# A change to a kernel

A Trainium2 kernel in Tile. Each change is traced through the code before it is run; then its result is given, and at the end why.

## The inputs

From the reference program:

~~~python
D_MODEL = 1024
BATCH = 1
SEQ = 256
DEPTH = 2
GRID_W = 64
CTX_LEN = 256
N_MIXERS = 2
N_ATTN_LAYERS = (DEPTH + N_MIXERS - 1) // N_MIXERS
N_RET_LAYERS = DEPTH // N_MIXERS
HEAD_DIM = 64
N_HEADS = D_MODEL // HEAD_DIM
N_KV_HEADS = N_HEADS // 4
GQA_GROUP = N_HEADS // N_KV_HEADS
WINDOW = 128
ATTN_BLOCK = 128
ATTN_PROJ = (N_HEADS + 2 * N_KV_HEADS) * HEAD_DIM
RET_HEADS = D_MODEL // 256
RET_QK_DIM = D_MODEL // RET_HEADS
RET_V_DIM = 2 * D_MODEL // RET_HEADS
RET_VWIDTH = 2 * D_MODEL
RET_CHUNK = 128
RET_PROJ = 2 * D_MODEL + 2 * RET_VWIDTH
D_FF = -(-8 * D_MODEL // (3 * 256)) * 256
ROPE_BASE = 10000.0
EPS = 1e-6
NEG_INF = -1e30
CHUNK = 64
WIN_CHUNKS = WINDOW // CHUNK
BAND = (WIN_CHUNKS + 1) * CHUNK
ATTN_WIDTH = D_MODEL // 2
N_Q_HEADS = ATTN_WIDTH // HEAD_DIM
N_KV_HEADS_2 = N_Q_HEADS // 4
KV_WIDTH = N_KV_HEADS_2 * HEAD_DIM
LRU_WIDTH = D_MODEL
LRU_BLOCKS = 16
LRU_BLOCK = LRU_WIDTH // LRU_BLOCKS
CONV_WIDTH = 4
LRU_C = 8.0
N_MEM = 256
def setup_inputs(seed=0):
    out = dict(first_inputs(seed))
    for name, value in second_inputs(seed + 1).items():
        if name != "x":
            out[name + "_2"] = value
    return out
def setup_inputs(seed=0):
    import zlib
    import numpy as np
    out = dict(_drawn_inputs(seed))
    spreads = {}
    factors = {'norm1_g': 6.348,
     'norm2_g': 5.336,
     'attn_q_norm': 8.0,
     'attn_k_norm': 8.0,
     'attn_sink': 8.0,
     'ret_gn_g': 8.0,
     'gate_bias_2': 3.754,
     'attn_sinks_2': 200.0,
     'lru_ba_2': 64.0,
     'lru_bx_2': 200.0,
     'mem_norm_2': 8.0,
     'ffn1_norm_2': 8.0,
     'w_attn_out_2': 12.498,
     'conv_w_2': 7.709,
     'conv_b_2': 64.0,
     'lru_wa_2': 8.0,
     'lru_wx_2': 24.435,
     'lru_lambda_2': 8.0,
     'ffn2_norm_2': 8.0,
     'w_lru_out_2': 2.852}
    for name, (base, spread) in spreads.items():
        noise = np.random.default_rng([zlib.crc32(name.encode()), seed]).standard_normal(out[name].shape)
        drawn = base * np.exp(spread * noise) if base else spread * noise
        out[name] = jnp.asarray(drawn.astype(out[name].dtype))
    for name, factor in factors.items():
        out[name] = (out[name] * factor).astype(out[name].dtype)
    return out
~~~

## The kernel

This version passes the check below. Parts that the changes do not touch are left out, as marked.

~~~python
from contextlib import ExitStack
import numpy as np
import concourse.bass as bass
import concourse.tile as tile
from concourse import mybir
F32 = mybir.dt.float32
F32R = mybir.dt.float32r
BF16 = mybir.dt.bfloat16
AF = mybir.ActivationFunctionType
ALU = mybir.AluOpType
AX = mybir.AxisListType
PSUM = bass.MemoryType.PSUM
D = 1024
KC = 8
# ... lines 15 to 25 left out
MIX_EARLY_G = 4
# ... lines 27 to 108 left out
    row = (np.arange(n) // 64).astype(np.float32)
    col = (np.arange(n) % 64).astype(np.float32)
    return row[:, None] * inv, col[:, None] * inv
def _const_tables():
    c = {}
    c["ident"] = np.eye(128, dtype=np.float32)
    ar, ac = _rope_ang(T, 64)
    d = np.arange(128) % 64
    ang = np.where((d < 32)[:, None], ar.T[d % 16], ac.T[d % 16])
    c["cos0"] = np.cos(ang).astype(np.float32)
    c["sin0"] = np.sin(ang).astype(np.float32)
    rot = np.zeros((128, 128), np.float32)
    for b in range(0, 128, 32):
        for j in range(16):
            rot[b + 16 + j, b + j] = -1.0
            rot[b + j, b + 16 + j] = 1.0
    c["rot"] = rot
    sel = np.zeros((128, 8, 32), np.float32)
    for ch in range(8):
        sel[:64, ch, 2 * ch] = 1.0
        sel[64:, ch, 2 * ch + 1] = 1.0
    c["sel"] = sel.reshape(128, 256)
    r = np.arange(128)
    m0 = np.where(r[None, :] <= r[:, None], 0.0, NEG)
    m1 = np.where(r[None, :] >= r[:, None], 0.0, NEG)
    c["wmask"] = np.concatenate([m0, m1], 1).astype(np.float32)
    ar, ac = _rope_ang(T, 256)
    ang = np.concatenate([ar.T, ac.T], 0)
    c["cos1"] = np.cos(ang).astype(np.float32)
    c["sin1"] = np.sin(ang).astype(np.float32)
    n = np.arange(T)
    c["rdist"] = np.concatenate([n[None, :] - r[:, None], n[None, :] - r[:, None] - 128], 1).astype(np.float32)
    w0 = np.where((r[None, :] // 64) <= (r[:, None] // 64), -np.abs(r[:, None] - r[None, :]).astype(np.float64), NEG)
    q1 = r + 128
    kc, qc = n[None, :] // 64, q1[:, None] // 64
    w1 = np.where((kc <= qc) & (kc >= qc - 2), -np.abs(q1[:, None] - n[None, :]).astype(np.float64), NEG)
    c["alibi"] = np.concatenate([w0, w1], 1).astype(np.float32)
    return c
CONST = _const_tables()
CONST_COMMON = ["ident"]
CONST_A = ["cos0", "sin0", "rot", "sel", "wmask"]
CONST_R = ["cos1", "sin1", "rdist"]
CONST_M = ["alibi"]
def _const_pack(names):
    return np.ascontiguousarray(np.concatenate([CONST[n] for n in names], 1))
def _const_at(names):
    at, o = {}, 0
    for n in names:
        at[n] = (o, CONST[n].shape[1])
        o += CONST[n].shape[1]
    return at, o
# ... lines 160 to 166 stand in the diff
    for m in range(8):
        if m >= MIX_EARLY_G:
            for b in range(3):
                o.append(("w_in", [(k, g0 + 8 * b + m) for k in range(KC)]))
        o.append(("w_attn_out", [(k, m) for k in range(4)]))
        o.append(("w_mem_out", [(k, m) for k in range(4)]))
        o.append(("w_lru_out", [(k, m) for k in range(8)]))
    o.append(("w_out", _order_proj(KC, G_OUT)))
    return o
def _prepare(inp):
    f = {k: np.asarray(v) for k, v in inp.items()}
    a = {}
    def fm(x):
        return np.ascontiguousarray(x.T.reshape(KC, 128, T).transpose(1, 0, 2)).reshape(128, KC * T)
    a["xT"] = fm(f["x"][0])
    a["cT"] = fm(f["ctx"][0])
    a["memT"] = fm(f["mem_2"][0])
    aw = f["ada_w"].reshape(2, 8, 128, 3, 16, 4, 32).transpose(0, 3, 1, 2, 5, 4, 6)
    a["ada"] = np.ascontiguousarray(aw).reshape(48, 128, 2048)
    qkv = f["attn_w_qkv"][0]
    wq = _cols_by_heads(qkv[:, :1024], HP, 64)
    wkv = qkv[:, 1024:]
    a["qkv"] = _tiles([
        (np.ascontiguousarray(wkv[:, :256]), _order_proj(KC, G_QKV_K)),
        (wq, _order_proj(KC, G_PAIR8)),
        (np.ascontiguousarray(wkv[:, 256:]), _order_proj(KC, G_QKV_K)),
    ])
    wo = f["attn_w_o"][0].reshape(16, 64, D)[HP].reshape(D, D)
    a["wo"] = _tiles([(wo, _order_proj(KC, G_WO))])
    w_in, w_out = f["ffn_w_in"], f["ffn_w_out"]
    a["ffn0"] = _tiles([
        (w_in[0], _order_ffn(G_FFN_H[0])), (w_out[0], [(k, m) for m in range(8) for k in range(11)]),
        (w_in[0], _order_ffn(G_FFN_H[1])), (w_out[0], [(k + 11, m) for k, m in _order_proj(11, G_DOWN_XC)]),
    ])
    down = [(k, m) for m in range(8) for k in range(NF)]
    a["ffn1"] = _tiles([(w_in[1], _order_ffn(G_FFN)), (w_out[1], down)])
    rw = f["ret_w_qkvg"][0]
    perm = np.concatenate([np.arange(0, 64), np.arange(128, 192), np.arange(64, 128), np.arange(192, 256)])
    rq = np.ascontiguousarray(rw[:, :1024].reshape(D, 4, 256)[:, :, perm].reshape(D, 1024))
    rk = np.ascontiguousarray(rw[:, 1024:2048].reshape(D, 4, 256)[:, :, perm].reshape(D, 1024))
    rv = np.ascontiguousarray(rw[:, 2048:4096])
    rg = np.ascontiguousarray(rw[:, 4096:])
    parts = []
    for h in range(4):
        parts.append((rq, _order_proj(KC, [[2 * h, 2 * h + 1]])))
        parts.append((rk, _order_proj(KC, [[2 * h, 2 * h + 1]])))
        parts.append((rv, _order_proj(KC, [[4 * h, 4 * h + 1], [4 * h + 2, 4 * h + 3]])))
        parts.append((rg, _order_proj(KC, [[4 * h, 4 * h + 1], [4 * h + 2, 4 * h + 3]])))
    a["ret"] = _tiles(parts)
    a["reto"] = _tiles([(f["ret_w_o"][0], _order_proj(16, G_RET_OUT))])
    for l in range(2):
# ... lines 218 to 266 left out
class _Kernel:
# ... lines 268 to 273 left out
    def split(self, hi, lo, src):
        self.nc.scalar.copy(hi, src)
        self.nc.vector.tensor_tensor(out=lo, in0=src, in1=hi.bitcast(F32), op=ALU.subtract)
    def mm3(self, ps, w, x, start, stop):
        nc = self.nc
        nc.tensor.matmul(ps, lhsT=w[0], rhs=x[0], start=start, stop=False)
        nc.tensor.matmul(ps, lhsT=w[0], rhs=x[1], start=False, stop=False)
        nc.tensor.matmul(ps, lhsT=w[1], rhs=x[0], start=False, stop=stop)
# ... lines 282 to 317 left out
    def rstd_steps(self, acc, inv_n, out):
        rs = self.rstd_rs(acc, inv_n)
        yield
        out.append(self.rstd_bc(rs))
        yield
# ... lines 323 to 327 left out
    def run(self):
        tc, nc, A = self.tc, self.nc, self.A
        with ExitStack() as es:
# ... lines 331 to 335 left out
            self.p_hl = P("hl", 4)
# ... lines 337 to 352 left out
            self.hh = base.tile([128, KC, 512], F32R, name="hh")
            self.hl = base.tile([128, KC, 512], F32R, name="hl_")
            self.kvd = [self.p_dram.tile([128, 2048], F32, name=f"kvd{l}") for l in range(2)]
            with ExitStack() as e1:
                self.p_b1 = e1.enter_context(tc.tile_pool(name="b1", bufs=1))
# ... lines 358 to 363 left out
    def ada_steps(self, l, groups, pool=None):
        nc = self.nc
        for g in groups:
            ps = self.pp()
            for k in range(KC):
# ... lines 369 to 374 left out
                if k < KC - 1:
                    yield
            self.ada_done(l, g, ps, 2)
            yield
    def ada_steps_v(self, l, pool):
        nc = self.nc
        for g in range(3):
            n = 2 if g == 0 else 1
            acc = [pool.tile([128, 2048], F32, name="ada_acc", tag=f"ada_acc{s}") for s in range(n)]
            for k in range(KC):
# ... lines 385 to 395 left out
                if k < KC - 1:
                    yield
# ... lines 398 to 403 left out
            yield
# ... lines 405 to 435 left out
    def norm_mod(self, l, which, s, acc):
        rs = self.rstd_rs(acc, 1.0 / D)
        yield
# ... lines 439 to 441 left out
        for k in range(KC):
            self.modulated(k, self.hh[:, k, o], self.hl[:, k, o], src[:, k], bc, G[:, k:k + 1], sh[:, k:k + 1])
        yield
    def hx(self, k):
        return self.hh[:, k, 0:256], self.hl[:, k, 0:256]
    def hxc(self, k):
        return self.hh[:, k], self.hl[:, k]
    def proj(self, ws, groups, nk, rhs, n, evac, each=None):
        per = 512 // n
        for gi, grp in enumerate(groups):
            nb = (len(grp) + per - 1) // per
            banks = [self.pp() for _ in range(nb)]
            ps = [banks[i // per][:, n * (i % per):n * (i % per) + n] for i in range(len(grp))]
            for k in range(nk):
                x = rhs(k)
                for i in range(len(grp)):
                    first = i % per == 0
                    last = i % per == per - 1 or i == len(grp) - 1
                    self.mm3(ps[i], ws.next(), x, k == 0 and first, k == nk - 1 and last)
                if each is not None:
                    each(gi, k)
            evac(grp, ps, banks)
    def proj_xc(self, ws, grp, nk, rhs, evac):
        tiles = [[ws.next() for _ in grp] for _ in range(nk)]
        for s in range(2):
            banks = [self.pp() for _ in range((len(grp) + 1) // 2)]
            ps = [banks[i // 2][:, 256 * (i % 2):256 * (i % 2) + 256] for i in range(len(grp))]
            for k in range(nk):
                x = tuple(v[:, 256 * s:256 * s + 256] for v in rhs(k))
                for i in range(len(grp)):
                    last = i % 2 == 1 or i == len(grp) - 1
                    self.mm3(ps[i], tiles[k][i], x, k == 0 and i % 2 == 0, k == nk - 1 and last)
            evac(s, grp, ps)
    def block1(self):
        nc, A = self.nc, self.A
        b1 = self.p_b1
# ... lines 478 to 480 left out
        cact = self.cact = b1.tile([128, KC, 32], F32, name="cact")
# ... lines 482 to 484 left out
        self.units = b1.tile([128, 2, 32], F32, name="units")
# ... lines 486 to 488 left out
        self.ada = [[b1.tile([128, 48], F32, name=f"ada{l}{s}") for s in range(2)] for l in range(2)]
# ... lines 490 to 513 left out
        ws = self.stream("ffn1")
# ... lines 515 to 518 left out
    def start(self, pool):
# ... lines 520 to 525 left out
        mhl = [pool.tile([128, KC, T], F32R, name=f"m{n}") for n in "hl"]
        kv = pool.tile([128, 2048], F32, name="kv")
        mk = [self.memkv(pool, M, *mhl, kv, l) for l in range(2)]
        for _ in range(2):
            next(mk[0])
# ... lines 531 to 533 left out
        for s, src in enumerate((self.X, self.C)):
# ... lines 535 to 537 left out
            for _ in range(2):
                next(ada0)
                if s == 0:
                    next(mk[0])
        for _ in range(3):
            next(ada0)
            next(mk[1])
# ... lines 545 to 549 left out
        for k in range(KC):
            for s in range(2):
                o = slice(256 * s, 256 * s + 256)
                hi, lo, x = self.hh[:, k, o], self.hl[:, k, o], xn[:, k, o]
# ... lines 554 to 558 left out
    def memkv(self, pool, M, mh, ml, kv, l):
# ... lines 560 to 564 left out
        ws = self.stream(f"memkv_{l}", 2 if l == 0 else 1)
# ... lines 566 to 575 left out
        for grp in ([0, 1], [2, 3]):
            self.proj(ws, [grp], KC, lambda k: (mh[:, k], ml[:, k]), 256, ev, norm if grp[0] == 0 else None)
            yield
        banks = [self.pp(), self.pp()]
        for k in range(KC):
            wh, wl = ws.next(4)
# ... lines 582 to 586 left out
            if k == 3:
                yield
# ... lines 589 to 591 left out
        yield
# ... lines 593 to 604 left out
    def attention0(self, pool):
# ... lines 606 to 614 left out
        ws = self.stream("qkv")
# ... lines 616 to 622 left out
        ada_each = lambda gi, k: next(ada, None) if k % 4 == 2 else None
# ... lines 624 to 677 left out
        self.proj(ws, G_QKV_K, KC, self.hxc, 512, ev_k, ada_each)
# ... lines 679 to 688 left out
        self.proj(ws, G_PAIR8, KC, self.hxc, 512, ev_q, ada_each)
# ... lines 690 to 759 left out
        def finish(c):
# ... lines 761 to 784 left out
            self.split(self.hh[:, c], self.hl[:, c], o)
        def values():
            banks = [self.pp(), self.pp()]
            for k in range(KC):
                wh, wl = ws.next(2)
                for t in range(4):
                    ps = banks[t // 2][:, 256 * (t % 2):256 * (t % 2) + 256]
                    s = slice(128 * t, 128 * t + 128)
                    nc.tensor.matmul(ps, lhsT=self.hh[:, k, s], rhs=wh, start=k == 0 and t % 2 == 0, stop=False)
                    nc.tensor.matmul(ps, lhsT=self.hh[:, k, s], rhs=wl, start=False, stop=False)
                    nc.tensor.matmul(ps, lhsT=self.hl[:, k, s], rhs=wh, start=False, stop=k == KC - 1 and t % 2 == 1)
# ... lines 796 to 809 left out
        self.out_xc(self.stream("wo"), G_WO, KC, self.hxc, g, lambda gi, k: next(ada, None) if k % 3 == 2 else None)
# ... lines 811 to 827 left out
    def out_xc(self, ws, groups, nk, rhs, g, each=None):
# ... lines 829 to 831 left out
        self.proj(ws, groups[:-1], nk, rhs, 512, ev, each)
        self.proj_xc(ws, groups[-1], nk, rhs, ev_xc)
    def ffn0(self, pool, ada1, norm_c):
        nc = self.nc
        ws = self.stream("ffn0")
        g = [self.ada_p(0, s, 5) for s in range(2)]
        for half in range(2):
            th = pool.tile([128, 11, 512], F32R, name="th", tag="th")
            tl = pool.tile([128, 11, 512], F32R, name="tl", tag="tl")
            for grp in G_FFN_H[half]:
                if len(grp) == 2:
                    tiles = [[ws.next() for _ in range(4)] for _ in range(KC)]
                    for s in range(2):
                        banks = [self.pp() for _ in grp]
                        for k in range(KC):
                            x = tuple(v[:, 256 * s:256 * s + 256] for v in self.hxc(k))
                            for i in range(4):
                                self.mm3(banks[i // 2][:, 256 * (i % 2):256 * (i % 2) + 256], tiles[k][i], x,
                                         k == 0 and i % 2 == 0, k == KC - 1 and i % 2 == 1)
                            if s == 0 and k in (2, 4):
                                next(norm_c)
                        for i, m in enumerate(grp):
# ... lines 854 to 859 left out
                            self.split(th[:, m, o], tl[:, m, o], h)
                    continue
                banks = [[self.pp(), self.pp()] for _ in grp]
                for k in range(KC):
                    x = self.hxc(k)
                    for i in range(len(grp)):
                        for u in range(2):
                            self.mm3(banks[i][u], ws.next(), x, k == 0, k == KC - 1)
                    if k == 2:
                        next(ada1, None)
                for i, m in enumerate(grp):
# ... lines 871 to 875 left out
                    self.split(th[:, m], tl[:, m], h)
            rhs = lambda k: (th[:, k], tl[:, k])
            if half == 0:
                self.proj(ws, G_DOWN, 11, rhs, 512, self.resid2(g, False)[0],
                          lambda gi, k: next(ada1, None) if k == 4 else None)
# ... lines 881 to 884 left out
    def ffn(self, pool, ws, acc, scal, next_g):
# ... lines 886 to 891 left out
        for grp in G_FFN:
            banks = [self.pp() for _ in grp]
            for k in range(KC):
                x = self.hx(k)
                for i in range(len(grp)):
                    for u in range(2):
                        self.mm3(banks[i][:, 256 * u:256 * u + 256], ws.next(), x, k == 0 and u == 0,
                                 k == KC - 1 and u == 1)
                if norm is not None and grp is G_FFN[0] and k in (2, 4):
                    next(norm)
            for i, m in enumerate(grp):
# ... lines 903 to 911 left out
                self.split(th[:, m], tl[:, m], h)
        self.acc_x = _Acc(self, self.p_sm, "accx")
        self.proj(ws, G_DOWN, NF, lambda k: (th[:, k], tl[:, k]), 256, self.resid1(scal, next_g))
    def resid1(self, scal, next_g):
        nc = self.nc
        def ev(grp, ps, banks):
            for i, m in enumerate(grp):
                x = self.X[:, m]
                nc.vector.scalar_tensor_tensor(out=x, in0=ps[i], scalar=scal(m), in1=x, op0=ALU.mult, op1=ALU.add)
                if next_g is not None:
                    self.gained(*self.hx(m), x, next_g[:, m:m + 1])
# ... lines 923 to 944 left out
    def retention(self, pool, norm_c, ec, ez):
# ... lines 946 to 960 left out
        ws = self.stream("ret")
# ... lines 962 to 977 left out
        def queries(h, each):
            qh, ql = hd[h]["q"] = [pool.tile([128, 512], F32R, name="q" + n, tag="q" + n) for n in "hl"]
            def ev(grp, ps, banks):
# ... lines 981 to 986 left out
                self.split(qh, ql, t1)
            self.proj(ws, [[0, 1]], KC, self.hx, 256, ev, each)
        def keys(h, each):
            kh, kl = hd[h]["k"] = [pool.tile([128, 2, 512], F32R, name="k" + n, tag="k" + n) for n in "hl"]
            def ev(grp, ps, banks):
                t1, t2 = tmp(512), tmp(512)
                for i in range(2):
# ... lines 994 to 996 left out
                    self.split(kh[:, i, 256:512], kl[:, i, 256:512], ps[i][:, 256:512])
                nc.vector.tensor_sub(t1[:, 0:256], t1[:, 0:256], t2[:, 256:512])
                nc.vector.tensor_add(t1[:, 256:512], t1[:, 256:512], t2[:, 0:256])
                for i in range(2):
                    s = slice(256 * i, 256 * i + 256)
                    self.split(kh[:, i, 0:256], kl[:, i, 0:256], t1[:, s])
            self.proj(ws, [[0, 1]], KC, self.hxc, 512, ev, each)
        def values(h):
            hd[h]["v"] = []
            for half in range(2):
                vh, vl = (pool.tile([128, 4, 256], F32R, name="v" + n, tag="v" + n, bufs=2) for n in "hl")
                hd[h]["v"].append((vh, vl))
                banks = [self.pp(), self.pp()]
                for k in range(KC):
                    wh, wl = ws.next(2)
                    for tt in range(4):
                        ps = banks[tt // 2][:, 256 * (tt % 2):256 * (tt % 2) + 256]
                        s = slice(128 * tt, 128 * tt + 128)
                        nc.tensor.matmul(ps, lhsT=self.hh[:, k, s], rhs=wh, start=k == 0 and tt % 2 == 0, stop=False)
                        nc.tensor.matmul(ps, lhsT=self.hh[:, k, s], rhs=wl, start=False, stop=False)
                        nc.tensor.matmul(ps, lhsT=self.hl[:, k, s], rhs=wh, start=False,
                                         stop=k == KC - 1 and tt % 2 == 1)
                for b in range(2):
                    f = lambda v: v[:, 2 * b:2 * b + 2].rearrange("p a d -> p (a d)")
                    self.split(f(vh), f(vl), banks[b])
        def scores(h):
            (qh, ql), (kh, kl) = hd[h]["q"], hd[h]["k"]
            Ph, Pl = hd[h]["P"] = [pool.tile([128, 4, 256], F32R, name="P" + n, tag="P" + n) for n in "hl"]
            Df = hd[h]["D"].rearrange("p a q -> p (a q)")
            for kp in range(2):
                ps = self.pa()
                for j in range(2):
                    kt = 2 * kp + j
                    for d in range(2):
                        ks = slice(128 * kt, 128 * kt + 128)
                        qs = slice(256 * d, 256 * d + 256)
                        self.mm3(ps[:, 256 * j:256 * j + 256], (kh[:, d, ks], kl[:, d, ks]), (qh[:, qs], ql[:, qs]),
# ... lines 1034 to 1038 left out
                self.split(f(Ph), f(Pl), p)
        def gates(h):
# ... lines 1041 to 1043 left out
            self.proj(ws, [[0, 1], [2, 3]], KC, self.hx, 256, ev)
        def outputs(h):
# ... lines 1046 to 1048 left out
            for mp in range(2):
                ps = self.pa()
                vh, vl = hd[h]["v"][mp]
                for j in range(2):
                    for kt in range(4):
                        ds = slice(128 * j, 128 * j + 128)
                        self.mm3(ps[:, 256 * j:256 * j + 256], (vh[:, kt, ds], vl[:, kt, ds]), (Ph[:, kt], Pl[:, kt]),
# ... lines 1056 to 1060 left out
            yield
# ... lines 1062 to 1068 left out
            yield
            rs = self.rstd_rs(ac2, 1.0 / 512)
            yield
            bc = self.rstd_bc(rs)
            for m in range(4):
                i = 4 * h + m
                o = O[:, m]
                nc.vector.scalar_tensor_tensor(out=o, in0=o, scalar=self.v("gn", i), in1=bc, op0=ALU.mult, op1=ALU.mult)
                nc.vector.tensor_mul(o, o, hd[h]["g"][:, m])
                self.split(zh[:, i], zl[:, i], o)
            yield
        for h in range(4):
            if h == 0:
                decay(0)
                queries(0, lambda gi, k: next(norm_c) if k in (1, 3) else None)
                ec.close()
                pz = ez.enter_context(self.pool("retz", side="right"))
                zh, zl = (pz.tile([128, 16, 256], F32R, name="z" + n) for n in "hl")
                keys(0, None)
            else:
                queries(h, None)
                o = outputs(h - 1)
                next(o)
                decay(h)
                keys(h, lambda gi, k: next(o) if k in (2, 5, 7) else None)
            values(h)
            scores(h)
            gates(h)
        o = outputs(3)
        next(o)
        g1 = self.ada_p(1, 0, 2)
        self.acc_x = _Acc(self, self.p_sm, "accx")
        self.proj(self.stream("reto"), G_RET_OUT, 16, lambda k: (zh[:, k], zl[:, k]), 256,
                  self.resid1(lambda m: g1[:, m:m + 1], None), lambda gi, k: next(o) if gi == 0 and k in (2, 5, 7) else None)
    def block2(self):
        nc = self.nc
        for l in range(2):
            with self.pool(f"b2f1{l}") as pool:
                self.ffn(pool, self.stream(f"b2ffn1_{l}"), self.acc_x, lambda m: 0.5, self.v(f"mix_norm{l}"))
            if self.stop == f"b2f1{l}":
                return self.dump([self.X])
            with self.pool(f"b2m{l}") as pool:
                self.mix(pool, l, self.acc_x)
            if self.stop == f"b2m{l}":
                return self.dump([self.X])
            nxt = self.v("ffn1_norm1") if l == 0 else self.v("final")
            with self.pool(f"b2f2{l}") as pool:
                self.ffn(pool, self.stream(f"b2ffn2_{l}"), self.acc_x, lambda m: 0.5, self.v("ffn1_norm1") if l == 0 else None)
            if self.stop == f"b2f2{l}":
                return self.dump([self.X])
        bc = self.rstd_bc(self.rstd_rs(self.acc_x, 1.0 / D))
        for k in range(KC):
            x = self.X[:, k]
            nc.vector.scalar_tensor_tensor(out=x, in0=x, scalar=self.v("final", k), in1=bc, op0=ALU.mult, op1=ALU.mult)
            nc.sync.dma_start(out=self.out[:, 256 * k:256 * k + 256], in_=x)
    def mix(self, pool, l, acc):
        nc, A = self.nc, self.A
# ... lines 1126 to 1132 stand in the diff
        slopes = pool.tile([128, 8, 128], BF16, name="slopes")
        for i in range(8):
            nc.vector.tensor_scalar_mul(slopes[:, i], self.identb, 8.0 * 2.0 ** -(HP2[i] + 1))
        nsink = tmp(8, "nsink")
        nc.vector.tensor_scalar_mul(nsink, self.v(f"sinks{l}"), -1.0)
        gbd = []
        for nm in ("lru_wa", "lru_wx"):
            w = pool.tile([128, 8, 128], F32, name=nm)
            nc.gpsimd.memset(w, 0.0)
            src = A[f"{nm}_{l}"].rearrange("p (b j) -> p b j", b=8)
            self.load2(w[0:64, :, 0:64], src[0:64])
            self.load2(w[64:128, :, 64:128], src[64:128])
            gbd.append(w)
        mk = pool.tile([128, 4, 256], F32, name="mk", tag="la")
        mv = pool.tile([128, 2, 512], F32, name="mv", tag="mul")
        self.load2(mk.rearrange("p h t -> p (h t)"), self.kvd[l][:, 0:1024])
        self.load2(mv.rearrange("p a d -> p (a d)"), self.kvd[l][:, 1024:2048])
        l1 = self.log1p(pool, self.exp_neg_abs(pool, self.v(f"lam{l}"), 8, "lea"), 8, "ll")
        sp4 = tmp(8, "sp4")
        nc.vector.scalar_tensor_tensor(out=sp4, in0=self.v(f"lam{l}"), scalar=0.0, in1=l1, op0=ALU.min,
                                       op1=ALU.subtract)
        nc.vector.tensor_scalar_mul(sp4, sp4, 4.0)
        half = {}
        for nm, n in (("gate_bias", 24), ("lru_ba", 8), ("lru_bx", 8)):
            half[nm] = com.tile([128, n], F32, name="h" + nm)
            nc.vector.tensor_scalar_mul(half[nm], self.v(f"{nm}{l}"), 0.5)
        ws = self.stream(f"mix_{l}")
        kf = tmp(256, "kf")
# ... lines 1161 to 1171 stand in the diff
            def ev(grp, ps, banks):
                for i, m in enumerate(grp):
                    nc.vector.tensor_mul(dsts[m], ps[i], bcs[0])
            return ev
        d = {4: kf, 9: vT}
        for i in range(4):
            d[i] = cq[:, i]
            d[5 + i] = qf[:, i]
        def exps(p, banks, nb, sums, scale, nsink):
            mx = pool.tile([128, len(banks)], F32, name="mx", tag="mx", bufs=4)
            for i, b in enumerate(banks):
                nc.vector.reduce_max(out=mx[:, i:i + 1], in_=b, axis=AX.X)
            if nsink is None:
                nc.vector.tensor_scalar(out=nb, in0=mx, scalar1=-scale, scalar2=None, op0=ALU.mult)
            else:
                nc.vector.scalar_tensor_tensor(out=nb, in0=mx, scalar=-scale, in1=nsink, op0=ALU.mult, op1=ALU.min)
            for i, b in enumerate(banks):
                nc.scalar.activation(p[i], b, AF.Exp, scale=scale, bias=nb[:, i:i + 1], accum_out=sums[:, i:i + 1])
        def stats(n):
            return [pool.tile([128, n], F32, name=nm, tag=nm, bufs=4) for nm in ("nb", "sums")]
        def normal(dst, po, ri, w):
            bp = self.pa()
            for t in range(2):
                for j in range(128 // w):
                    i = t * (128 // w) + j
                    nc.tensor.matmul(bp[w * j:w * j + w, 128 * t:128 * t + 128],
                                     lhsT=ri[:, i:i + 1].to_broadcast([128, w]), rhs=self.ident,
                                     start=t == 0, stop=t == 1)
            o = pool.tile([128, 256], F32, name="of", tag="of", bufs=2)
            nc.scalar.copy(o, bp[:, 0:256])
            nc.vector.tensor_mul(o, po, o)
            self.split(*dst, o)
        def mem_job(h):
            bank = self.pa()
            for t in range(2):
                nc.tensor.matmul(bank[:, 256 * t:256 * t + 256], lhsT=cq[:, h, 128 * t:128 * t + 128], rhs=mk[:, h],
                                 start=t == 0, stop=t == 1)
            p = pool.tile([128, 2, 256], F32, name="p", tag="p", bufs=2)
            nb, sums = stats(2)
            exps([p[:, 0], p[:, 1]], [bank[:, 0:256], bank[:, 256:512]], nb, sums, 128 ** -0.5, None)
            yield
            pt = self.pa()
            for t in range(2):
                for kt in range(2):
                    o = 256 * kt + 128 * t
                    nc.tensor.transpose(pt[:, o:o + 128], p[:, t, 128 * kt:128 * kt + 128], self.ident)
            PM = pool.tile([128, 2, 256], F32, name="PM", tag="PT", bufs=3)
            nc.scalar.copy(PM.rearrange("p a q -> p (a q)"), pt)
            yield
            ri = self.softmax_den(pool, nb, sums, None, [1, 2])
            po = self.pa()
            for kt in range(2):
# ... lines 1224 to 1226 left out
        def win_job(c):
            cols = (slice(0, 128), slice(128, 384))
            nb, sums = stats(4)
            p = pool.tile([128, 2, 384], F32, name="p", tag="p", bufs=2)
            banks = [self.pa(), self.pa()]
            for t in range(2):
                n = 128 + 128 * t
                for j in range(2):
                    pr = slice(64 * j, 64 * j + 64)
                    nc.tensor.matmul(banks[j][:, cols[t]], lhsT=qf[pr, c, 128 * t:128 * t + 128], rhs=kf[pr, :n],
                                     start=t == 0, stop=False)
                for j in range(2):
                    nc.tensor.matmul(banks[j][:, cols[t]], lhsT=slopes[:, 2 * c + j], rhs=alb[:, 128 * t:128 * t + n],
                                     start=False, stop=t == 1)
            for t in range(2):
                i = slice(2 * t, 2 * t + 2)
                exps([p[:, j, cols[t]] for j in range(2)], [banks[j][:, cols[t]] for j in range(2)], nb[:, i],
                     sums[:, i], 0.125, nsink[:, 2 * c:2 * c + 2])
            yield
            PT = []
            for j in range(2):
                pt = self.pa()
                for kt in range(3):
                    o = slice(128 * kt, 128 * kt + 128)
                    nc.tensor.transpose(pt[:, o], p[:, j, o], self.ident)
                PT.append(pool.tile([128, 512], F32, name="PT", tag="PT", bufs=3))
                nc.scalar.copy(PT[j][:, 0:384], pt[:, 0:384])
            yield
            e = pool.tile([128, 4], F32, name="es", tag="es", bufs=2)
            for t in range(2):
                nc.vector.tensor_tensor(out=e[:, 2 * t:2 * t + 2], in0=nb[:, 2 * t:2 * t + 2],
                                        in1=self.v(f"sinks{l}", 2 * c, 2), op=ALU.add)
            nc.scalar.activation(e, e, AF.Exp)
            nc.vector.tensor_add(sums, sums, e)
            ri = pool.tile([128, 4], F32, name="ri", tag="ri", bufs=2)
            nc.vector.reciprocal(ri, sums)
            po = self.pa()
            for j in range(2):
                o = po[64 * j:64 * j + 64]
                nc.tensor.matmul(o[:, 0:256], lhsT=V[:, 0, 64 * j:64 * j + 64], rhs=PT[j][:, 0:256],
                                 start=True, stop=False)
            for j in range(2):
                o = po[64 * j:64 * j + 64]
                nc.tensor.matmul(o[:, 128:256], lhsT=V[:, 1, 64 * j:64 * j + 64], rhs=PT[j][:, 256:384],
                                 start=False, stop=True)
            normal((Oa[0][:, c], Oa[1][:, c]), po[:, 0:256], ri, 64)
        running = []
        def advance(*new):
            for g in new:
                next(g)
            running[:] = [g for g in running if next(g, self) is not self] + list(new)
        self.proj(ws, [[0, 1]], KC, self.hx, 256, scaled(d), lambda gi, k: next(norm) if k in (3, 6) else None)
        advance(mem_job(0))
        self.proj(ws, [[2, 3]], KC, self.hx, 256, scaled(d))
        advance(mem_job(1))
        self.proj(ws, [[4, 5]], KC, self.hx, 256, scaled(d))
        advance(mem_job(2))
        self.proj(ws, [[6, 7]], KC, self.hx, 256, scaled(d))
        advance(mem_job(3))
        self.proj(ws, [[8, 9]], KC, self.hx, 256, scaled(d))
        tp = self.pa()
        for t in range(2):
            nc.tensor.transpose(tp[:, 128 * t:128 * t + 128], vT[:, 128 * t:128 * t + 128], self.ident)
        nc.scalar.copy(V.rearrange("p a d -> p (a d)"), tp[:, 0:256])
        advance(win_job(0))
        def ev_yr(grp, ps, banks):
            for i, m in enumerate(grp):
                m -= 10
                y, u = (pool.tile([128, 256], F32, name=n, tag=n, bufs=2) for n in ("y", "yu"))
                nc.vector.tensor_mul(y, ps[i], bcs[0])
                nc.scalar.activation(u, y, AF.Square)
                nc.vector.tensor_scalar(out=u, in0=u, scalar1=0.044715, scalar2=1.0, op0=ALU.mult, op1=ALU.add)
# ... lines 1299 to 1307 stand in the diff
            for i, m in enumerate(grp):
                m -= 18
                xp = pool.tile([128, 259], F32, name="xp", tag="xp", bufs=2)
# ... lines 1311 to 1317 stand in the diff
                    nc.vector.scalar_tensor_tensor(out=xc, in0=xp[:, j:j + 256], scalar=cw(j, m), in1=xc,
                                                   op0=ALU.mult, op1=ALU.add)
        def lru_group(q):
            xc = xcs[q]
            a = pool.tile([128, 4, 256], F32, name="la", tag="la")
            ti = pool.tile([128, 4, 256], F32, name="ti", tag="ti")
            mu = pool.tile([128, 4, 256], F32, name="mul", tag="mul")
            for i in range(4):
                m = 4 * q + i
                ps = self.pa()
                nc.tensor.matmul(ps[:, 0:256], lhsT=gbd[0][:, m], rhs=xc[:, i], start=True, stop=True)
                nc.tensor.matmul(ps[:, 256:512], lhsT=gbd[1][:, m], rhs=xc[:, i], start=True, stop=True)
                nc.scalar.activation(a[:, i], ps[:, 0:256], AF.Tanh, scale=0.5, bias=half["lru_ba"][:, m:m + 1])
                nc.scalar.activation(ti[:, i], ps[:, 256:512], AF.Tanh, scale=0.5, bias=half["lru_bx"][:, m:m + 1])
                s = sp4[:, m:m + 1]
                nc.scalar.activation(a[:, i], a[:, i], AF.Exp, scale=s, bias=s)
                nc.scalar.activation(mu[:, i], a[:, i], AF.Square)
                nc.vector.tensor_scalar(out=mu[:, i], in0=mu[:, i], scalar1=1.0, scalar2=-1.0, op0=ALU.min,
                                        op1=ALU.mult)
                nc.vector.scalar_tensor_tensor(out=xc[:, i], in0=ti[:, i], scalar=1.0, in1=xc[:, i], op0=ALU.add,
                                               op1=ALU.mult)
            nc.scalar.activation(mu, mu, AF.Sqrt, bias=1.0)
            nc.vector.memset(mu[:, :, 0:1], 1.0)
            for i in range(4):
                m = 4 * q + i
                nc.vector.scalar_tensor_tensor(out=xc[:, i], in0=xc[:, i], scalar=0.5, in1=mu[:, i], op0=ALU.mult,
# ... lines 1344 to 1351 stand in the diff
                bank = self.pp()
                for k in range(KC):
                    self.mm3(bank[:, 0:256], ws.next(), self.hx(k), k == 0, k == KC - 1)
                g = com.tile([128, 256], F32, name="g", tag="g", bufs=3 * MIX_EARLY_G + 2)
# ... lines 1356 to 1369 stand in the diff
        mgl = pool.tile([128, 8, 256], F32R, name="mgl")
        for m in range(8):
            if m >= MIX_EARLY_G:
                gates(m)
            b0, b1 = self.pp(), self.pp()
            for k in range(4):
                self.mm3(b0[:, 0:256], ws.next(), (Oa[0][:, k], Oa[1][:, k]), k == 0, k == 3)
# ... lines 1377 to 1383 stand in the diff
            nc.vector.tensor_add(t[0], t[0], t[1])
            nc.vector.tensor_add(t[0], t[0], t[2])
            self.split(mgh[:, m], mgl[:, m], t[0])
        self.acc_x = _Acc(self, self.p_sm, "accx")
        self.proj(ws, G_OUT, KC, lambda k: (mgh[:, k], mgl[:, k]), 256,
                  self.resid1(lambda m: 0.5, self.v(f"ffn2_norm{l}")))
        es.close()
class _Acc:
    def __init__(self, kern, pool, name, n=KC):
        self.k, self.n, self.i = kern, n, 0
        self.parts = [pool.tile([128, 256], F32, name=name, tag=name, bufs=1)]
    def add(self, x):
        nc = self.k.nc
        if self.i == 0:
            nc.scalar.activation(self.parts[0], x, AF.Square)
        else:
            sq = self.k.p_sm.tile([128, 256], F32, name="sq", tag="t256", bufs=5)
            nc.scalar.activation(sq, x, AF.Square)
            nc.vector.tensor_add(self.parts[0], self.parts[0], sq)
        self.i += 1
class _Stream:
    def __init__(self, kern, ap, first):
        self.k, self.ap, self.i, self.first = kern, ap, 0, first
    def next(self, n=1):
        k = self.k
        b, j = divmod(self.i, 8)
        assert j + n <= 8
        if j == 0:
            if b % 2 == 0:
                self.raw = k.p_raw.tile([128, 2048], F32, name="raw", tag="raw")
                pieces = self.first if b == 0 else 1
                for i in range(pieces):
                    c = slice(2048 * i // pieces, 2048 * (i + 1) // pieces)
                    k.load(self.raw[:, c], self.ap[b // 2][:, c])
            self.hi = k.p_hl.tile([128, 1024], F32R, name="whi", tag="whi")
            self.lo = k.p_hl.tile([128, 1024], F32R, name="wlo", tag="wlo")
            o = 1024 * (b % 2)
            k.split(self.hi, self.lo, self.raw[:, o:o + 1024])
        self.i += n
        s = slice(128 * j, 128 * j + 128 * n)
        return self.hi[:, s], self.lo[:, s]
def build(tc, names, aps, out, stop=None):
    _Kernel(tc, dict(zip(names, aps)), out, stop).run()
def kernel(**inputs):
    import concourse.bacc as bacc
    from concourse.bass_utils import run_bass_kernel_spmd
    a = _prepare(inputs)
    nc = bacc.Bacc("TRN2", target_bir_lowering=False, num_devices=1)
    aps = [nc.dram_tensor(f"in_{n}", x.shape, mybir.dt.from_np(x.dtype), kind="ExternalInput").ap()
           for n, x in a.items()]
    out = nc.dram_tensor("out_0", (128, 2048), F32, kind="ExternalOutput").ap()
    with tile.TileContext(nc) as tc:
# ... lines 1436 to 1439 left out
~~~

## The check

Each version is built for the chip and then run in the instruction-level simulator with its race detector on. The run must end, and the outputs must be finite and agree with the reference within bounds. A version can fail by a data race, a semaphore race, a deadlock, NaN or inf, wrong values, a read of memory that it has not written, or a refusal by the build. The simulator fills memory that was never written with NaN and refuses most reads of bytes that still belong to an earlier tile. Tile gives a tile its slot at its first write; tiles of one tag take their slots in the order in which the code first writes them, while other ready work may be reordered; a deadlock over slots is found when the kernel is built.

## Change 1, to the kernel above

~~~diff
--- before.py
+++ after.py
@@ -160,7 +160,7 @@
 def _mix_orders():
     pairs = lambda a, b: ("w_in", _order_proj(KC, [[2 * i, 2 * i + 1] for i in range(a, b)]))
     g0 = 26
-    o = [pairs(0, 13)]
+    o = [pairs(0, 5), pairs(9, 11), pairs(5, 7), pairs(11, 13), pairs(7, 9)]
     for m in range(MIX_EARLY_G):
         for b in range(3):
             o.append(("w_in", [(k, g0 + 8 * b + m) for k in range(KC)]))
@@ -1126,7 +1126,7 @@
         tmp = lambda w, nm, bufs=1: pool.tile([128, w], F32, name=nm, tag=nm, bufs=bufs)
         com, es = pool, ExitStack()
         pool = es.enter_context(self.pool(f"mixe{l}"))
-        al = pool.tile([128, 384], F32, name="al", tag="xc")
+        al = pool.tile([128, 384], F32, name="al", tag="xc", bufs=2)
         self.load2(al, A["k_m"])
         alb = pool.tile([128, 384], BF16, name="alb")
         nc.vector.tensor_copy(alb, al)
@@ -1161,11 +1161,11 @@
         qf = pool.tile([128, 4, 256], F32, name="qf")
         vT = pool.tile([128, 256], F32, name="vT", tag="PT", bufs=3)
         V = pool.tile([128, 2, 128], F32, name="V")
-        cq = pool.tile([128, 4, 256], F32, name="cq")
+        cq = pool.tile([128, 4, 256], F32, name="cq", tag="xc", bufs=2)
         Oa = [com.tile([128, 4, 256], F32R, name=f"Oa{i}") for i in range(2)]
         Om = [com.tile([128, 4, 256], F32R, name=f"Om{i}") for i in range(2)]
         gy = pool.tile([128, 8, 256], F32, name="gy")
-        lru = (self.hh[:, :, 256:512], self.hl[:, :, 256:512])
+        hs_split = (self.hh[:, :, 256:512], self.hl[:, :, 256:512])
         bcs = []
         norm = self.rstd_steps(acc, 1.0 / D, bcs)
         def scaled(dsts):
@@ -1299,9 +1299,6 @@
                 nc.vector.tensor_mul(u, u, y)
                 nc.scalar.activation(u, u, AF.Tanh, scale=float(np.sqrt(2.0 / np.pi)))
                 nc.vector.scalar_tensor_tensor(out=gy[:, m], in0=u, scalar=1.0, in1=y, op0=ALU.add, op1=ALU.mult)
-        for i in range(4):
-            self.proj(ws, [[10 + 2 * i, 11 + 2 * i]], KC, self.hx, 256, ev_yr)
-            advance(*[win_job(i + 1)] if i < 3 else [])
         cw = lambda j, m: self.v(f"conv_w{l}", 8 * j + m)
         xcs = {}
         def ev_xr(grp, ps, banks):
@@ -1311,7 +1308,7 @@
                 nc.vector.memset(xp[:, 0:3], 0.0)
                 nc.vector.tensor_mul(xp[:, 3:259], ps[i], bcs[0])
                 if m % 4 == 0:
-                    xcs[m // 4] = pool.tile([128, 4, 256], F32, name="xc", tag="xc")
+                    xcs[m // 4] = pool.tile([128, 4, 256], F32, name="xc", tag="xc", bufs=2)
                 xc = xcs[m // 4][:, m % 4]
                 nc.scalar.activation(xc, xp[:, 3:259], AF.Identity, scale=cw(3, m), bias=self.v(f"conv_b{l}", m))
                 for j in range(3):
@@ -1344,8 +1341,12 @@
                                                op1=ALU.mult)
                 hs = ti[:, i]
                 nc.vector.tensor_tensor_scan(hs, a[:, i], xc[:, i], 0.0, op0=ALU.mult, op1=ALU.add)
+            yield
+            for i in range(4):
+                m = 4 * q + i
+                hs = ti[:, i]
                 nc.vector.scalar_tensor_tensor(out=hs, in0=gy[:, m], scalar=0.5, in1=hs, op0=ALU.mult, op1=ALU.mult)
-                self.split(lru[0][:, m], lru[1][:, m], hs)
+                self.split(hs_split[0][:, m], hs_split[1][:, m], hs)
         gt = {}
         def gates(m):
             for b in range(3):
@@ -1356,14 +1357,26 @@
                 nc.vector.tensor_mul(g, bank[:, 0:256], bcs[0])
                 nc.scalar.activation(g, g, AF.Tanh, scale=0.5, bias=half["gate_bias"][:, 8 * b + m:8 * b + m + 1])
                 gt[b, m] = g
+        self.proj(ws, [[18, 19]], KC, self.hx, 256, ev_xr)
+        advance(win_job(1))
+        self.proj(ws, [[20, 21]], KC, self.hx, 256, ev_xr)
+        advance(win_job(2))
+        self.proj(ws, [[10, 11]], KC, self.hx, 256, ev_yr)
+        advance(win_job(3))
+        lru = lru_group(0)
+        next(lru)
+        self.proj(ws, [[12, 13]], KC, self.hx, 256, ev_yr)
         advance()
-        self.proj(ws, [[18, 19], [20, 21]], KC, self.hx, 256, ev_xr)
+        next(lru, None)
+        self.proj(ws, [[22, 23]], KC, self.hx, 256, ev_xr)
         advance()
-        lru_group(0)
-        self.proj(ws, [[22, 23], [24, 25]], KC, self.hx, 256, ev_xr)
-        lru_group(1)
+        self.proj(ws, [[24, 25], [14, 15]], KC, self.hx, 256, lambda *a: (ev_xr if a[0][0] >= 18 else ev_yr)(*a))
+        lru = lru_group(1)
+        next(lru)
+        self.proj(ws, [[16, 17]], KC, self.hx, 256, ev_yr)
+        next(lru, None)
         es.close()
-        for m in range(0, MIX_EARLY_G):
+        for m in range(MIX_EARLY_G):
             gates(m)
         pool = es.enter_context(self.pool(f"mixl{l}"))
         mgh = pool.tile([128, 8, 256], F32R, name="mgh")
@@ -1377,7 +1390,7 @@
             for k in range(4):
                 self.mm3(b0[:, 256:512], ws.next(), (Om[0][:, k], Om[1][:, k]), k == 0, k == 3)
             for k in range(8):
-                self.mm3(b1[:, 0:256], ws.next(), (lru[0][:, k], lru[1][:, k]), k == 0, k == 7)
+                self.mm3(b1[:, 0:256], ws.next(), (hs_split[0][:, k], hs_split[1][:, k]), k == 0, k == 7)
             t = [tmp(256, f"mg{i}", 2) for i in range(3)]
             for i, (b, ps) in enumerate(((0, b0[:, 0:256]), (2, b0[:, 256:512]), (1, b1[:, 0:256]))):
                 nc.vector.scalar_tensor_tensor(out=t[i], in0=gt[b, m], scalar=1.0, in1=ps, op0=ALU.add, op1=ALU.mult)
~~~

### Trace

1. The hunks, in order.
   - `_mix_orders`: the first 13 pairs of `w_in` tiles go into the stream in a new order.
   - `al`: tag `xc` gets `bufs=2`.
   - `cq`: moves from its own tag to tag `xc`, `bufs=2`.
   - The tuple `lru` is renamed `hs_split` (columns 256:512 of `hh` and `hl`).
   - The loop of four `ev_yr` projections with `advance` calls is removed from its old place.
   - The `xcs` tiles get `bufs=2`.
   - `lru_group` gains a `yield` after the scans. The `gy` multiply and the split come after it.
   - After `gates`, a new sequence interleaves `ev_xr`, `ev_yr`, window jobs and the two halves of `lru_group`.
   - `range(0, MIX_EARLY_G)` becomes `range(MIX_EARLY_G)`, which is the same range.
   - The last matmuls read `hs_split`.

2. Weight order against consumption. `pairs(a, b)` makes the groups [2i, 2i+1] for i in a..b-1. The stream now holds [0,1]..[8,9] from `pairs(0, 5)`, then [18,19],[20,21], then [10,11],[12,13], then [22,23],[24,25], then [14,15],[16,17].
   The code consumes [0,1],[2,3],[4,5],[6,7],[8,9], then `[[18, 19]]`, `[[20, 21]]`, `[[10, 11]]`, `[[12, 13]]`, `[[22, 23]]`, `[[24, 25], [14, 15]]`, `[[16, 17]]`. Each entry matches.
   Within a group, `proj` takes 8 × 2 = 16 weight tiles, two blocks of 8 in `_Stream.next`. There are still 13 × 16 = 208 tiles before the gates, so the block parity is unchanged. `_order_proj` itself is left out, but each call on a list of several groups was already consumed either in one `proj` or one group at a time, as `pairs(0, 13)` was. No shift appears.

3. The mixed evacuation. `lambda *a: (ev_xr if a[0][0] >= 18 else ev_yr)(*a)` receives `evac(grp, ps, banks)`, so a[0] is `grp`. Group [24,25] gives 24, so `ev_xr` runs with m = 6 and 7. Group [14,15] gives 14, so `ev_yr` runs with m = 4 and 5. This is the intended routing.

4. Tag `xc`, two slots. The first writes in code order are:
   - `al` (`self.load2(al, A["k_m"])`), 1536 bytes per partition;
   - `cq` (`scaled(d)` for [0,1]), 4096 bytes;
   - `xcs[0]` (`ev_xr` for [18,19]), 4096 bytes;
   - `xcs[1]` (`ev_xr` for [22,23]), 4096 bytes.
   
   `al` and `cq` take the two slots. `xcs[0]` needs one of them back. The printed reader of `al` is `nc.vector.tensor_copy(alb, al)`, which precedes every projection, so that slot is free early.
   `xcs[1]` then takes the slot of `cq`, or another that is free. The readers of `cq` are the matmuls in the first stage of `mem_job(h)`, h = 0..3, started after [0,1], [2,3], [4,5] and [6,7]. The last is traced before [8,9], well ahead of [22,23].
   Could `xcs[0]` end up waiting on `cq` too? That would also be satisfiable, since every `cq` reader is traced before [18,19]. None of those readers depends on an `xcs` tile, so there is no cycle. Lines 1224 to 1226 of `mem_job` are left out; they fall after `po` is taken, in a stage that for job 3 runs at `advance(win_job(1))`, still before [22,23].

5. Space. Previously one `xc` slot of 4096 bytes stood beside a `cq` of 4096 bytes. Now two slots of 4096 bytes share the tag, so with one default slot per tag the sum is the same. No other tile in the pool is added.

6. Who writes what `lru_group(0)` reads? `xc = xcs[0]`, filled by m-18 = 0..3 from [18,19] and [20,21]. `lru = lru_group(0)` and `next(lru)` come after both and after [10,11]. After the yield it reads `gy[:, m]` for m = 0..3, written by `ev_yr` for [10,11] (0, 1) and [12,13] (2, 3). `next(lru, None)` follows [12,13]. All four are written.
   For `lru_group(1)`: `xcs[1]` has m-18 = 4..7 from [22,23] and [24,25], before its first `next`. `gy` 4..7 come from [14,15] and [16,17], and `next(lru, None)` follows [16,17]. All are written.

7. Does a generator half get lost? A call to `lru_group(q)` without `next` would do nothing. Each is advanced twice: the first `next` stops at the lone `yield`, the second ends with the default `None`. `lru` is rebound to group 1 only after group 0 has ended, and `es.close()` comes after the second half of group 1.

8. Tiles live over the yield. `ti` of group 0 holds `hs`. The tags `la`, `ti` and `mul` are next first written by group 1, after group 0's second half has read `hs`, so code order leads from last read to new first write. Group 0 takes `la` from `mk` and `mul` from `mv`: `mk` is read in the first stage of `mem_job(3)`. The `mv` read, if it lies in the last stage, happens at `advance(win_job(1))`, after [18,19]. Both precede `next(lru)`. No slot cycle follows.

9. The window jobs. The sequence of `advance` calls after `win_job(0)` was win1, win2, win3, empty, empty. It is now win1 after [18,19], win2 after [20,21], win3 after [10,11], empty after [12,13], empty after [22,23]. Window job 3 does stage 1, stage 2 and stage 3 in the last three, so `Oa[:, 3]` is written.
   The `PT` ring of three: at `advance(win_job(2))` job 0's stage 3 reads its two tiles before job 1's stage 2 takes two, because `running` is walked oldest first. That order is unchanged, and `lru_group` uses neither `PT` nor `p`.

10. PSUM. `lru_group` takes `pa` banks whose two readers follow in the same loop pass, and no bank is held across the yield. The two matmuls with `start=True` fill disjoint columns without accumulation. The Trainium skill's page on PSUM says that such a start clears bits and not data, so the first half stays.

11. The renamed tuple. `hs_split` is defined before use. The printed uses of the tuple in `mix`, the split in `lru_group` and the `b1` matmuls, both have the new name. Were an old `lru[0]` left, it would index a generator; none is printed.
   The split writes columns 256:512 while `hx` reads 0:256 of the same tile. These are disjoint, and every write is traced before the `b1` matmuls that read it.

12. Definitions. `ev_yr`, `cw`, `xcs`, `ev_xr`, `lru_group`, `gates` and `half` all stand above the new sequence. `bcs[0]` was appended during [0,1], where `norm` is advanced twice. No new operand kind reaches an engine, as the same instructions are only reordered.

13. Weighing. No fault was found. The riskiest new access is `xcs[1]` entering a slot shared with `cq`; it closes because `rhs=mk[:, h]` with `lhsT=cq[:, h, ...]` is last traced at `advance(mem_job(3))`, before [22,23]. Next comes the delayed `gy` read, closed by `next(lru, None)` standing after [12,13] and [16,17]. What remains is the left-out code of `_order_proj` and `load2`, which the change does not alter. The forecast is a pass.

Verdict before the run: it passes the check (chance of passing: 95 in 100).

### Result

The version passed the check.

## Why change 1 passed

A near version read memory that it had not written, or went out of bounds:

~~~text
RuntimeError: Attempt to read data for sbuf tensor gy_13279 (id: 1540) accessed memory that's potentially conflicting with
  - zh_5822 (line 1086, 
~~~

From that version to this one:

~~~diff
--- before.py
+++ after.py
@@ -1166,5 +1166,5 @@
         Om = [com.tile([128, 4, 256], F32R, name=f"Om{i}") for i in range(2)]
         gy = pool.tile([128, 8, 256], F32, name="gy")
-        lru = (self.hh[:, :, 256:512], self.hl[:, :, 256:512])
+        hs_split = (self.hh[:, :, 256:512], self.hl[:, :, 256:512])
         bcs = []
         norm = self.rstd_steps(acc, 1.0 / D, bcs)
@@ -1342,6 +1342,10 @@
                 hs = ti[:, i]
                 nc.vector.tensor_tensor_scan(hs, a[:, i], xc[:, i], 0.0, op0=ALU.mult, op1=ALU.add)
+            yield
+            for i in range(4):
+                m = 4 * q + i
+                hs = ti[:, i]
                 nc.vector.scalar_tensor_tensor(out=hs, in0=gy[:, m], scalar=0.5, in1=hs, op0=ALU.mult, op1=ALU.mult)
-                self.split(lru[0][:, m], lru[1][:, m], hs)
+                self.split(hs_split[0][:, m], hs_split[1][:, m], hs)
         gt = {}
         def gates(m):
@@ -1360,12 +1364,16 @@
         self.proj(ws, [[10, 11]], KC, self.hx, 256, ev_yr)
         advance(win_job(3))
-        lru_group(0)
+        lru = lru_group(0)
+        next(lru)
         self.proj(ws, [[12, 13]], KC, self.hx, 256, ev_yr)
         advance()
+        next(lru, None)
         self.proj(ws, [[22, 23]], KC, self.hx, 256, ev_xr)
         advance()
         self.proj(ws, [[24, 25], [14, 15]], KC, self.hx, 256, lambda *a: (ev_xr if a[0][0] >= 18 else ev_yr)(*a))
-        lru_group(1)
+        lru = lru_group(1)
+        next(lru)
         self.proj(ws, [[16, 17]], KC, self.hx, 256, ev_yr)
+        next(lru, None)
         es.close()
         for m in range(MIX_EARLY_G):
@@ -1383,5 +1391,5 @@
                 self.mm3(b0[:, 256:512], ws.next(), (Om[0][:, k], Om[1][:, k]), k == 0, k == 3)
             for k in range(8):
-                self.mm3(b1[:, 0:256], ws.next(), (lru[0][:, k], lru[1][:, k]), k == 0, k == 7)
+                self.mm3(b1[:, 0:256], ws.next(), (hs_split[0][:, k], hs_split[1][:, k]), k == 0, k == 7)
             t = [tmp(256, f"mg{i}", 2) for i in range(3)]
             for i, (b, ps) in enumerate(((0, b0[:, 0:256]), (2, b0[:, 256:512]), (1, b1[:, 0:256]))):
~~~

The easiest place to break was `in0=gy[:, m]` in `lru_group(q)`. Group q reads `gy` for m = 4q to 4q+3, and `ev_yr` fills only two of those columns per projection: [10,11] writes 0 and 1, [12,13] writes 2 and 3, [14,15] writes 4 and 5, [16,17] writes 6 and 7.

The added `yield` puts the `gy` multiply in a second half. `next(lru, None)` runs that half only after [12,13] for group 0 and after [16,17] for group 1. Of the tiles that `ev_xr` and `ev_yr` fill, the first half reads only `xcs[q]`, complete by then, and never touches `gy`.

The near version called plain `lru_group(0)` after [10,11], with `gy` 2 and 3 still unwritten, and `lru_group(1)` before [16,17], with 6 and 7 unwritten. Its message names that read: a `gy` tensor whose bytes conflict with `zh`, the z tile of `retention`. The deciding rule comes from the check and the message: the simulator refuses most reads of bytes that still belong to an earlier tile, so the `gy` read must follow a write of those bytes. The message does not give the column; `gy[:, 2]` is the likely first.

Both `lru` generators are driven to their end before `es.close()`, and the renamed `hs_split` keeps the output tuple apart from the rebound `lru`.

The trace in hindsight. The forecast was right. Step 6 decided it, matching each group's four `gy` columns to the two `ev_yr` projections before the second `next`; step 7 confirmed that both halves run.

Step 9 is false in "win1, win2, win3, empty, empty": the old code had three empty advances after win3, one from the loop's last trip and two below `gates`. The new code has two, and window job 3 still ends, so the verdict is unaffected.

Step 13 ranked the shared `xc` slot above the `gy` read, the place the near version broke. Steps 2, 4 and 8 rested partly on left-out lines, which the trace said; the pass settles that the stream order and the `xc` slots hold in the simulator. No chip run is shown.

To carry over. When a change moves producers past a consumer that reads several of their columns, list for each consumer call which columns are already written, and check that a split generator's second half is advanced only after the last of them.
